# A change to a kernel

A Trainium2 kernel in raw Bass. Each change is traced through the code before it is run; then its result is given, and at the end why.

## The inputs

From the reference program:

~~~python
D_MODEL = 1024
BATCH = 1
SEQ = 256
DEPTH = 2
HEAD_DIM = 64
BRANCH_DIM = 512
CONV_CH = BRANCH_DIM
CONV_K = 3
ATT_HEADS = BRANCH_DIM // HEAD_DIM
ATT_DIM = ATT_HEADS * HEAD_DIM
RWKV_HEADS = BRANCH_DIM // HEAD_DIM
RWKV_DIM = RWKV_HEADS * HEAD_DIM
DECAY_LORA = 64
AAA_LORA = 64
GATE_LORA = 128
N_BRANCH = 3
MIX_DIM = CONV_CH + ATT_DIM + RWKV_DIM
MOBA_BLOCK = 256
MOBA_TOPK = 3
MOBA_Q_CHUNK = 32
ROPE_THETA = 10000.0
D_FF = 2816
N_EXPERTS = 8
EXPERT_TOPK = 2
MOE_ROWS = 256
LN_EPS = 1e-5
GN_EPS = 64e-5
DN_ALPHA = (2 * DEPTH) ** 0.25
DN_BETA = (8 * DEPTH) ** -0.25
N_DENSE = (DEPTH + 1) // 2
N_MOE = DEPTH // 2
IN_SPLITS = [CONV_CH] * 3 + [ATT_DIM] * 3 + [RWKV_DIM] * 3 + [DECAY_LORA, AAA_LORA, GATE_LORA] + [D_MODEL] * N_BRANCH
P_TOTAL = sum(IN_SPLITS)
SHIFT_DIM = 3 * RWKV_DIM + DECAY_LORA + AAA_LORA + GATE_LORA
kernel_name = "hybrid_conv_moba_rwkv7_deepnorm_moe"
_drawn_inputs = setup_inputs
def setup_inputs(seed: int = 0) -> dict:
    key = jax.random.key(seed)
    ks = jax.random.split(key, 32)
    n = lambda i, shape, s: jax.random.normal(ks[i], shape, jnp.float32) * s
    L = DEPTH
    return {
        "x": n(0, (BATCH, SEQ, D_MODEL), 1.0),
        "w_in": n(1, (L, D_MODEL, P_TOTAL), D_MODEL ** -0.5),
        "conv_w": n(2, (L, CONV_K, CONV_CH), CONV_K ** -0.5),
        "shift_mu": jax.random.uniform(ks[3], (L, SHIFT_DIM), jnp.float32),
        "decay_w0": jax.random.uniform(ks[4], (L, RWKV_DIM), jnp.float32, -4.0, 0.5),
        "decay_w2": n(5, (L, DECAY_LORA, RWKV_DIM), 0.1 * DECAY_LORA ** -0.5),
        "aaa_a0": n(6, (L, RWKV_DIM), 0.1),
        "aaa_w2": n(7, (L, AAA_LORA, RWKV_DIM), AAA_LORA ** -0.5),
        "gate_w2": n(8, (L, GATE_LORA, RWKV_DIM), GATE_LORA ** -0.5),
        "k_k": 1.0 + n(9, (L, RWKV_DIM), 0.1),
        "k_a": 1.0 + n(10, (L, RWKV_DIM), 0.1),
        "r_k": n(11, (L, RWKV_HEADS, HEAD_DIM), 0.1),
        "gn_g": 1.0 + n(12, (L, RWKV_DIM), 0.1),
        "gn_b": n(13, (L, RWKV_DIM), 0.02),
        "w_branch": n(14, (L, MIX_DIM, D_MODEL), BRANCH_DIM ** -0.5),
        "w_out": n(15, (L, D_MODEL, D_MODEL), D_MODEL ** -0.5 * DN_BETA),
        "ln1_g": 1.0 + n(16, (L, D_MODEL), 0.1),
        "ln1_b": n(17, (L, D_MODEL), 0.02),
        "ln2_g": 1.0 + n(18, (L, D_MODEL), 0.1),
        "ln2_b": n(19, (L, D_MODEL), 0.02),
        "ffn_w_gate": n(20, (N_DENSE, D_MODEL, D_FF), D_MODEL ** -0.5),
        "ffn_w_up": n(21, (N_DENSE, D_MODEL, D_FF), D_MODEL ** -0.5),
        "ffn_w_down": n(22, (N_DENSE, D_FF, D_MODEL), D_FF ** -0.5 * DN_BETA),
        "router_w": n(23, (N_MOE, D_MODEL, N_EXPERTS), D_MODEL ** -0.5),
        "moe_w_gate": n(24, (N_MOE, N_EXPERTS, D_MODEL, D_FF), D_MODEL ** -0.5),
        "moe_w_up": n(25, (N_MOE, N_EXPERTS, D_MODEL, D_FF), D_MODEL ** -0.5),
        "moe_w_down": n(26, (N_MOE, N_EXPERTS, D_FF, D_MODEL), D_FF ** -0.5 * DN_BETA),
    }
def setup_inputs(seed=0):
    import zlib
    import numpy as np
    out = dict(_drawn_inputs(seed))
    spreads = {}
    factors = {'decay_w2': 8.0, 'aaa_a0': 5.771, 'k_k': 8.0, 'k_a': 2.775, 'gn_g': 3.312, 'gn_b': 8.0}
    for name, (base, spread) in spreads.items():
        noise = np.random.default_rng([zlib.crc32(name.encode()), seed]).standard_normal(out[name].shape)
        drawn = base * np.exp(spread * noise) if base else spread * noise
        out[name] = __import__('jax').numpy.asarray(drawn.astype(out[name].dtype))
    for name, factor in factors.items():
        out[name] = (out[name] * factor).astype(out[name].dtype)
    return out
~~~

## The kernel

This version passes the check below. Parts that the changes do not touch are left out, as marked.

~~~python
import math
from contextlib import ExitStack
import numpy as np
import concourse.bass as bass
from concourse import mybir
F32 = mybir.dt.float32
F32R = mybir.dt.float32r
I32 = mybir.dt.int32
U32 = mybir.dt.uint32
ALU = mybir.AluOpType
ACT = mybir.ActivationFunctionType
AX = mybir.AxisListType
P = 128
T = 256
D = 1024
KD = D // P
NT = T // P
L = 2
HD = 64
BR = 512
# ... lines 21 to 23 left out
NE = 8
# ... lines 25 to 31 left out
C_ID, C_BLK, C_ROT, C_SI, C_LEV = 0, P, 2 * P, 3 * P, 5 * P
C_COS = C_LEV + LEVELS * P
C_SIN = C_COS + T
C_END = C_SIN + T
E_ONE, E_IOTA, E_I8, E_END = 0, P, 3 * P, 3 * P + NE
R_TOP, R_EXP, R_IDX, R_GATE, R_ONE, R_TWO, R_MASK, R_POS, R_SUM, R_END = 0, 8, 10, 12, 16, 24, 32, 40, 48, 56
PAR, NPAR = {}, 0
# ... lines 39 to 43 left out
SEGMENTS = (("lora", 4608, 1, 1), ("rkv", 3072, 6, 6), ("conv", 0, 6, 6), ("gate0", 4864, 4, 4), ("branch0", 0, 2, 4),
# ... lines 45 to 48 left out
MIX_UNITS = sum(s[2] for s in SEGMENTS)
MIX_JOBS = sum(s[3] for s in SEGMENTS)
# ... lines 51 to 56 left out
def layer_unit(l):
    return l * (MIX_UNITS + FFN_UNITS)
# ... lines 59 to 91 left out
def trunk(nc, x, x_t, w_in, w_branch, w_out, w2, gate_w2, par, const, const_att, const_moe, ln_gb,
          router, ffn_gate, ffn_up, ffn_down, moe_gate, moe_up, moe_down, out):
    ctx = ExitStack()
    with ctx:
        place = {"at": -(-nc.sbuf_base // 64) * 64}
        def sb_at(name, shape, offset, dt=F32):
            return nc.alloc_sbuf_tensor_at(name, shape, dt, offset=offset)
# ... lines 99 to 111 left out
        xtok = sb_at("xtok", [P, NT, D], xtok_at)
        cst = sb("cst", [P, C_END])
        prm = sb("prm", [P, L, NPAR])
        small = sb("small", [P, 128])
        w2_s = sb("w2_s", [P, 2, BR])
        gw2_s = sb("gw2_s", [P, BR])
        arena = place["at"]
        rkvl = sb("rkvl", [P, 14, T])
        share = sb("share", [P, 12, T])
        sgate = sb("sgate", [P, KD, T])
        t1, t2, t3, t4, t6, td = (sb(f"t_{n}", [P, 2, T]) for n in ("a", "r", "k", "g", "b", "d"))
        ar = sb("ar", [P, 4, 2, 2, P])
        sc_at = place["at"]
# ... lines 125 to 128 left out
        vtok = sb("vtok", [P, NT, 2 * P])
        bktok = sb("bktok", [P, 2, 2 * P])
        g_s = u_s = sb("gu_s", [P, 4, HD])
# ... lines 132 to 138 stand in the diff
        vatt = sb("vatt", [P, NT, BR])
        cat = sb("cat", [P, 3 * P])
        assert place["at"] <= end_of_sbuf
        place["at"] = arena
        xf = sb("xf", [P, KD, T])
        facc = sb("facc", [P, NT, D])
        y_sb = sb("y_sb", [P, D])
# ... lines 146 to 149 left out
        selgt = sb("selgt", [P, T])
        cmo = sb("cmo", [P, E_END])
        rt_s = sb("rt_s", [P, KD, NE])
        route = sb("route", [P, NT, R_END])
        idx = sb("idx", [P, NT, 8], U32)
        flag = sb("flag", [P, 2], I32)
        posm = sb("posm", [P, NT, NE])
        gsel = sb("gsel", [P, NT, NE])
        assert place["at"] <= sc_at
        gb = sb_at("gb", [P, 2, D], sc_at)
        W = [nc.alloc_psum_tensor(f"W{i}", [P, 512], F32) for i in range(3)]
        Y = [nc.alloc_psum_tensor(f"Y{i}", [P, 512], F32) for i in range(4)]
        E = nc.alloc_psum_tensor("E", [P, 512], F32)
        spill = nc.dram_tensor("x_spill", (T, D), F32, kind="Internal").ap()
        ident = cst[:, C_ID:C_ID + P]
# ... lines 165 to 176 left out
        S = {}
        def sem(name):
            if name not in S:
                S[name] = ctx.enter_context(nc.semaphore(name))
            return S[name]
# ... lines 182 to 190 left out
            def link(ins):
                n[0] += 1
                ins.then_inc(s, 1)
                eng.wait_ge(s, n[0])
# ... lines 195 to 197 left out
        def _(sp):
            def load(u, i, first, second):
                if u >= 3:
# ... lines 201 to 203 left out
                    sp.wait_ge(hi_done, split)
                    sp.wait_ge(lo_pool, split)
                    if u - 3 >= DVE_U0 or u == 3:
                        sp.wait_ge(lo_dve, split_dve)
                sp.dma_start(*first).then_inc(raw_full[u % 3], 16)
                sp.dma_start(*second).then_inc(raw_full[u % 3], 16)
# ... lines 210 to 213 left out
            def load_gate_up(u, i, wg, wu, row, col):
                d = raw[u % 3][:].rearrange("p (k c) -> p k c", k=KD)
                g, v = (w[bass.ds(row, D), bass.ds(col, P)].rearrange("(k p) c -> p k c", p=P) for w in (wg, wu))
# ... lines 217 to 222 left out
            def pair_loads(u, i, wg, wu, wd, row_in, row_hid):
                with sp.Fori(1, NPAIR) as j:
# ... lines 225 to 228 left out
            for k in range(4):
                c = slice(2 * k, 2 * k + 2)
                sp.dma_start(xf[:, c, :], x_t[:, c, :]).then_inc(sem(f"x_full{k}"), 16)
# ... lines 232 to 240 stand in the diff
                    elif kind.startswith("branch"):
                        for q in range(n):
                            load_rows(u + q, 0, w_branch[l, :, q * 512:(q + 1) * 512], where * BR, BT)
                    elif n % 3 == 0 and u >= 3:
                        with sp.Fori(0, n // 3) as i:
                            for s in range(3):
                                load_cols(u + s, i, w_in[l], where + 256 * s + 768 * i)
# ... lines 248 to 253 stand in the diff
                    load_gate_up(u + 1, 0, ffn_gate, ffn_up, 0, P)
                    pair_loads(u, 0, ffn_gate, ffn_up, ffn_down, 0, 0)
            def expert_loads(u):
                def first_pair(v, i, row):
                    load_gate_up(v, i, moe_gate, moe_up, row, 0)
                    load_gate_up(v + 1, i, moe_gate, moe_up, row, P)
                first_pair(u, 0, 0)
                with sp.Fori(0, NE - 1) as e:
                    pair_loads(u, NPAIR * e, moe_gate, moe_up, moe_down, D * e, DFF * e)
                    first_pair(u + 3, NPAIR * e + NPAIR - 1, D * e + D)
                pair_loads(u, NPAIR * (NE - 1), moe_gate, moe_up, moe_down, D * (NE - 1), DFF * (NE - 1))
            expert_loads(MOE_U0)
            sp.wait_ge(sem("flag_ready"), 1)
            with sp.If(sp.value_load(flag[0:1, 0:1], min_val=0, max_val=1)):
                expert_loads(END_U)
            for t in range(NT):
                sp.wait_ge(sem("out_ready"), t + 1)
                sp.dma_start(out[t * P:(t + 1) * P, :], xtok[:, t, :]).then_inc(sem("out_stored"), 16)
            sp.wait_ge(sem("out_stored"), 16 * NT)
        @block.tensor
        def _(pe):
# ... lines 275 to 330 left out
            def units(l, kind, a, b):
                u0, j0 = layer_unit(l) + UNIT0[kind], l * MIX_JOBS + JOB0[kind]
                if kind == "out":
                    for q in range(a, b):
                        out_unit(l, q, u0 + q).then_inc(w_used, 1)
# ... lines 336 to 341 left out
            def transpose(out_ap, in_ap):
                return nc.tensor.transpose(out_ap, in_ap, ident)
# ... lines 344 to 348 left out
            def lora_w(l, p):
                n = 2 * l + p
                if n == 0:
                    pe.wait_ge(sem("cst_full"), 16)
                if p == 0:
                    pe.wait_ge(sem("w2_full"), 16 * (l + 1))
# ... lines 355 to 456 left out
            def finish(l, p):
# ... lines 458 to 461 left out
                pe.wait_ge(sem("gw2_full"), 16 * (l + 1))
# ... lines 463 to 516 left out
                            last.then_inc(sem("xnt_done"), 1)
# ... lines 518 to 552 left out
            def first_pair(u, i, g, nt, fresh=None):
                gate_up(u, i, (0, 2 * g), nt, fresh)
                gate_up(u + 1, i, (1, 2 * g + 1), nt)
# ... lines 556 to 562 left out
            def middle_pairs(u, i, g, nt, n=None, follow=False):
                if n is None:
                    pair(u, i, g, nt, 1)
                    with pe.Fori(2, NPAIR) as j:
                        pair(u, i, g, nt, j)
                    return
                pair(u, i, g, nt, 1, lambda: pe.wait_ge(sem("facc_ready"), n + 1))
                with pe.Fori(2, NPAIR // 2) as j:
                    pair(u, i, g, nt, j)
                if follow:
                    pe.wait_ge(sem("sel_ready"), n + 2)
                    select_rows(0)
                with pe.Fori(NPAIR // 2, NPAIR - 1) as j:
                    pair(u, i, g, nt, j)
                if follow:
                    select_rows(1)
                pair(u, i, g, nt, NPAIR - 1)
# ... lines 580 to 594 left out
            def experts(u, g, q):
# ... lines 596 to 612 left out
                first_pair(u, 0, g, 1)
                with pe.Fori(0, NE - 1) as e:
                    expert(e, True)
                expert(NE - 1, False)
# ... lines 617 to 619 left out
            for l in range(L):
                for name, *args in TIMELINE:
                    if name in handlers:
                        handlers[name](l, *args)
                norm_transposes(2 * l)
                if l == 0:
                    first_pair(MIX_UNITS, 0, 0, NT, 1)
                    middle_pairs(MIX_UNITS, 0, 0, NT)
# ... lines 628 to 638 stand in the diff
            nc.tensor.matmul(Y[0][:, 32:40], strict, m0, start=True, stop=True)
            nc.tensor.matmul(Y[0][:, 40:48], ones, m0, start=True, stop=False)
            nc.tensor.matmul(Y[0][:, 40:48], strict, m1, start=False, stop=True)
            nc.tensor.matmul(Y[0][:, 48:56], ones, m0, start=True, stop=False)
            nc.tensor.matmul(Y[0][:, 48:56], ones, m1, start=False, stop=True).then_inc(sem("place_done"), 1)
            pe.wait_ge(sem("xtok_ready"), 3)
            experts(MOE_U0, NPAIR, 0)
            with pe.If(pe.value_load(flag[0:1, 0:1], min_val=0, max_val=1)):
                experts(END_U, NPAIR * (NE + 1), NE)
        @block.scalar
        def _(act):
            link = chained(act, "act_chain")
            A = nc.scalar.activation
            def split_hi(u, i=0):
                act.wait_ge(raw_full[u % 3], UD * (u // 3 + 1 + i))
                if u >= 3:
                    act.wait_ge(w_used, u - 2 + 3 * i)
                A(w_hi[u % 3][:], raw[u % 3][:], ACT.Copy).then_inc(hi_done, 1)
            def out_of_bank(kind, q, u, j):
                act.wait_ge(w_used, u + 1)
                dst = {"lora": rkvl[:, 12:14, :], "rkv": rkvl[:, 2 * q:2 * q + 2, :], "conv": share[:, 2 * q:2 * q + 2, :],
                       "qkv": share[:, 2 * q:2 * q + 2, :]}.get(kind, sgate[:, (2 * q) % KD:(2 * q) % KD + 2, :])
                A(dst, tiles(W[j % 3][:]), ACT.Sigmoid if kind.startswith("gate") else ACT.Copy)\
                    .then_inc(bank_free[j % 3], 1)
            def units(l, kind, a, b):
                u0, j0 = layer_unit(l) + UNIT0[kind], l * MIX_JOBS + JOB0[kind]
                if kind == "qkv":
                    act.wait_ge(sem("o_hi_ready"), 3 * l + 1)
                    act.wait_ge(sem("o_lo_ready"), 3 * l + 1)
                if kind in ("gate1", "gate2"):
                    wait_jobs(act, l * MIX_JOBS + JOB0[f"branch{int(kind[-1]) - 1}"] + 4)
                if kind == "out" or kind.startswith("branch"):
                    for q in range(a, b):
# ... lines 672 to 679 stand in the diff
                A(rkvl[:, 13, :], rkvl[:, 13, :], ACT.Sigmoid).then_inc(sem("lora_in_ready"), 1)
            def rate_w(l, p):
                n = 2 * l + p
                act.wait_ge(sem("lora_done"), 2 * n + 1)
                if n == 0:
                    act.wait_ge(sem("prm_full"), 16)
                if n:
                    act.wait_ge(sem("decayed_ready"), n)
                for m in range(2):
                    last = A(t1[:, m, :], tiles(E[:])[:, m, :], ACT.Sigmoid, bias=par_col(l, "w0", 2 * p + m))
                last.then_inc(sem("rate_w_ready"), 1)
            def rate_a(l, p):
                act.wait_ge(sem("lora_done"), 2 * (2 * l + p) + 2)
                for m in range(2):
                    last = A(t4[:, m, :], tiles(E[:])[:, m, :], ACT.Sigmoid, bias=par_col(l, "a0", 2 * p + m))
                last.then_inc(sem("rates_ready"), 1)
            def exps(l, p):
                n = 2 * l + p
                act.wait_ge(sem("decay_ready"), n + 1)
                A(t1[:], t1[:], ACT.Exp, scale=-KAPPA)
                A(t3[:], t2[:], ACT.Exp, scale=KAPPA).then_inc(sem("act_t3"), 1)
                act.wait_ge(sem("act_t3"), n + 1)
                A(t2[:], t2[:], ACT.Exp, scale=-KAPPA)
                A(state_decay[p], state_decay[p], ACT.Exp, scale=-KAPPA).then_inc(sem("exp_ready"), 1)
            def knorm(l, p):
                act.wait_ge(sem("ss_done"), 2 * l + p + 1)
                A(td[:].rearrange("p m t -> p (m t)"), E[:], ACT.Sqrt).then_inc(sem("knorm_ready"), 1)
            def tok(l, p):
                act.wait_ge(sem("tok_done"), 2 * l + p + 1)
                A(vtok[:].rearrange("p c v -> p (c v)"), E[:], ACT.Copy)
                A(bktok[:].rearrange("p c v -> p (c v)"), Y[0][:], ACT.Copy).then_inc(sem("tok_ready"), 1)
            def copy_x(n, v):
                at = 2 * (LEVELS - 1) * n + 2 * v
                for c in range(NT):
                    act.wait_ge(sem("x_done"), at + c + 1)
                    A(xm[:, 4 * c:4 * c + 4, :], tiles(Y[c][:], 4), ACT.Copy).then_inc(sem("x_ready"), 1)
            def invert(l, p):
                copy_x(2 * l + p, 0)
            def level(l, p, v):
                n = 2 * l + p
                at = 2 * (LEVELS - 1) * n + 2 * (v - 1)
                for c in range(NT):
                    act.wait_ge(sem("mx_done"), at + c + 1)
                    A(mt[:, 4 * c:4 * c + 4, :], tiles(Y[c][:], 4), ACT.Copy).then_inc(sem("mx_ready"), 1)
# ... lines 724 to 730 left out
            def heads(l):
                act.wait_ge(sem("pass_done"), 2 * l + 2)
                act.dma_start(cat[:], const_att).then_inc(sem("cat_full"), 16)
                if l == 0:
                    act.dma_start(w2_s[:], w2[1]).then_inc(sem("w2_full"), 16)
                    act.dma_start(gw2_s[:], gate_w2[1]).then_inc(sem("gw2_full"), 16)
# ... lines 737 to 753 left out
            def probs_t(l):
                for h in range(8):
                    act.wait_ge(sem("pt_done"), 8 * l + h + 1)
                    A(pr[:, h, :, :].rearrange("p s q -> p (s q)"), Y[h % 3][:, 0:3 * P], ACT.Copy).then_inc(sem("pt_ready"), 1)
            def att_out(l):
                act.wait_ge(w_used, layer_unit(l) + UNIT0["branch1"] + 2)
                act.wait_ge(sem("att_done"), 2 * l + 1)
                A(o_hi[:, 0:2, :], tiles(E[:]), ACT.Copy).then_inc(sem("o_half_ready"), 1)
                act.wait_ge(sem("att_done"), 2 * l + 2)
                A(o_hi[:, 2:4, :], tiles(Y[3][:]), ACT.Copy).then_inc(sem("o_hi_ready"), 1)
                act.wait_ge(sem("o_lo_ready"), 3 * l + 3)
                act.dma_start(gb[:], ln_gb[2 * l]).then_inc(sem("gb_full"), 16)
            def osplit(l, b):
                src = share if b == 0 else rkvl
# ... lines 768 to 771 left out
                act.wait_ge(w_used, layer_unit(l) + (UNIT0["branch0"] + 2 if b else 0))
                A(o_hi[:], src[:, 0:BT, :], ACT.Copy).then_inc(sem("o_hi_ready"), 1)
            def msplit(l, half):
                for q in (2 * half, 2 * half + 1):
                    act.wait_ge(sem("gated"), 8 * l + 4 + q + 1)
                    c = slice(2 * q, 2 * q + 2)
                    A(x_hi[:, c, :], merged[:, c, :], ACT.Copy).then_inc(sem("mhi_ready"), 1)
# ... lines 779 to 782 left out
                if l:
                    act.wait_ge(sem("spilled"), 16)
                act.dma_start(xtok[:], (spill if l else x).rearrange("(n p) d -> p n d", p=P)).then_inc(sem("xres_full"), 16)
                if l:
                    act.dma_start(cmo[:], const_moe).then_inc(sem("cmo_full"), 16)
                    act.dma_start(rt_s[:], router).then_inc(sem("cmo_full"), 16)
            def ln_scale(m):
                for t in range(NT):
                    act.wait_ge(sem("ln_var_ready"), NT * m + t + 1)
                    A(small[:, 50 + t:51 + t], small[:, 81 + 2 * t:82 + 2 * t], ACT.Sqrt, bias=small[:, 9:10])\
                        .then_inc(sem("ln_sd_ready"), 1)
            def ln_split(m):
                for k in range(4):
                    act.wait_ge(sem("xf_ready"), 4 * m + k + 1)
                    A(x_hi[:, 2 * k:2 * k + 2, :], xf[:, 2 * k:2 * k + 2, :], ACT.Copy).then_inc(sem("x_hi_ready"), 1)
            def silu(f, nt, used):
# ... lines 799 to 801 left out
                    act.wait_ge(sem("hid_ready"), f - 1)
                A(sil[:, odd, 0:nt, :], tiles(W[odd][:])[:, 0:nt, 0:P], ACT.Silu).then_inc(sem("silu_ready"), 1)
            def hid_hi(g, nt, used):
# ... lines 805 to 812 stand in the diff
            def pair(u, i, g, nt, j, ahead):
                v, w = u + 3 * (i + j - 1), i + j - 1
                split_hi(u + 4, w)
                silu((0, 2 * (g + j)), nt, v + 3)
                hid_hi(g + j - 1, nt, v + 2)
                split_hi(u + 5, w)
                silu((1, 2 * (g + j) + 1), nt, v + 4)
                if ahead:
                    split_hi(u + 6, w)
            def middle_pairs(u, i, g, nt, ahead=True):
                with act.Fori(1, NPAIR if ahead else NPAIR - 1) as j:
                    pair(u, i, g, nt, j, True)
                if not ahead:
                    pair(u, i, g, nt, NPAIR - 1, False)
            def rows_hi(n):
                act.wait_ge(sem("rows_done"), 2 * n + 2)
                for s in range(2):
                    last = A(x_hi[:, 4 * s:4 * s + 4, 0:P], tiles(Y[2 + s][:], 4), ACT.Copy)
                last.then_inc(sem("rows_hi"), 1)
            def last_down(u, i, g, nt, ahead=True, n=None):
# ... lines 833 to 836 left out
                if ahead and n is not None:
                    rows_hi(n + 1)
                if ahead:
                    split_hi(u + 4, i + NPAIR - 1)
            def experts(u, g, q, cold):
                def expert(e, follow):
                    n = q + e
                    middle_pairs(u, NPAIR * e, g + NPAIR * e, 1, follow)
                    last_down(u, NPAIR * e, g + NPAIR * e, 1, follow, n)
                    act.wait_ge(w_used, u + FFN_UNITS * (e + 1))
                    for h in range(2):
                        last = A(y_sb[:, h * 512:(h + 1) * 512], Y[h][:], ACT.Copy)
                    last.then_inc(sem("yrows_ready"), 1)
                    if follow:
                        first_pair(u + FFN_UNITS, NPAIR * e, g + NPAIR * e + NPAIR, 1)
                if cold:
                    split_hi(u)
                    split_hi(u + 1)
                rows_hi(q)
                first_pair(u, 0, g, 1)
# ... lines 857 to 892 stand in the diff
            act.dma_start(gb[:], ln_gb[3]).then_inc(sem("gb_full"), 16)
            experts(MOE_U0, NPAIR, 0, False)
            act.wait_ge(sem("flag_ready"), 1)
            with act.If(act.value_load(flag[0:1, 0:1], min_val=0, max_val=1)):
                experts(END_U, NPAIR * (NE + 1), NE, True)
            ln_scale(3)
        @block.gpsimd
        def _(pool):
            link = chained(pool, "pool_chain")
            def split_lo(u, i=0):
                pool.wait_ge(hi_done, u + 1 + 3 * i)
                c = slice(UN - POOL_MOE if u >= DVE_U0 or u == 0 else 0, UN)
                nc.gpsimd.tensor_tensor(w_lo[u % 3][:, c], raw[u % 3][:, c], w_hi[u % 3][:, c].bitcast(F32), ALU.subtract)\
                    .then_inc(lo_pool, 1)
# ... lines 907 to 921 stand in the diff
                        split_lo(u + 4 + s, i + j - 1)
                if ahead:
# ... lines 924 to 927 left out
            def experts(u, cold):
                for s in range(0 if cold else 2, 4):
                    split_lo(u + s)
                with pool.Fori(0, NE - 1) as e:
# ... lines 932 to 934 left out
                ffn(u, NPAIR * (NE - 1), False)
            nc.gpsimd.memset(small[:], 0.0).then_inc(sem("pool_zero"), 1)
            pool.wait_ge(sem("pool_zero"), 1)
            link(nc.gpsimd.memset(small[:, 8:9], GN_EPS))
            nc.gpsimd.memset(small[:, 9:10], LN_EPS).then_inc(sem("eps_ready"), 1)
            split_lo(0)
            split_lo(1)
            nc.gpsimd.memset(ar[:], 0.0).then_inc(sem("ar_zero"), 1)
            for l in range(L):
# ... lines 944 to 955 stand in the diff
                experts(END_U, True)
        @block.vector
        def _(dve):
# ... lines 959 to 963 left out
            def split_lo(u, i=0):
                dve.wait_ge(hi_done, u + 1 + 3 * i)
                c = slice(0, UN - POOL_MOE)
                V.tensor_tensor(w_lo[u % 3][:, c], raw[u % 3][:, c], w_hi[u % 3][:, c].bitcast(F32), ALU.subtract)\
                    .then_inc(lo_dve, 1)
            def units(l, kind, a, b):
                u0, j0 = layer_unit(l) + UNIT0[kind], l * MIX_JOBS + JOB0[kind]
                for q in range(a, b):
                    if u0 + q + 2 >= DVE_U0:
                        split_lo(u0 + q + 2)
                    if kind.startswith("branch"):
                        gate_unit(l, int(kind[-1]), q, u0 + q, j0 + 2 * q)
            def gate_unit(l, b, q, u, j):
                if q == 0:
                    wait_jobs(dve, l * MIX_JOBS + JOB0[f"branch{b}"])
                    if b == 0 and l:
                        dve.wait_ge(sem("spilled"), 16)
# ... lines 981 to 993 left out
            def shift(l, q):
                wait_jobs(dve, l * MIX_JOBS + (JOB0["lora"] if q == 6 else JOB0["rkv"] + q) + 1)
# ... lines 996 to 1062 left out
            def decayed(l, p):
# ... lines 1064 to 1067 left out
                for s, src in ((0, t1), (1, t2)):
                    for h in range(2):
                        rows = slice(h * HD, (h + 1) * HD)
                        last = V.tensor_copy(arv[rows, :, h, :, s, :], src[rows].rearrange("p m (c t) -> p m c t", c=NT))
# ... lines 1072 to 1075 left out
                mark(V.tensor_tensor(rkvl[:, 2 * p:2 * p + 2, :], tiles(Y[3][:]), rkvl[:, 8 + 2 * p:10 + 2 * p, :], ALU.mult),
                     "bonus_ready", n + 1)
            def mask_level(n, v, c):
# ... lines 1079 to 1084 stand in the diff
                    mark(V.tensor_tensor(sc[:, u].rearrange("p (b s) t -> p b (s t)", b=2), tiles(Y[(1 + u) % 4][:]), si, ALU.mult),
                         "score_ready", 8 * n + u + 1)
            def invert(l, p):
                n = 2 * l + p
                for c in range(NT):
                    link(mask_level(n, 0, c))
                    mark(V.tensor_tensor(xt[:, 4 * c:4 * c + 4, :], mt[:, 4 * c:4 * c + 4, :],
                                         ident.unsqueeze(1).to_broadcast([P, 4, P]), ALU.add),
# ... lines 1093 to 1095 left out
            def level(l, p, v):
                n = 2 * l + p
                for c in range(NT):
                    dve.wait_ge(sem("dxt_done"), 2 * (LEVELS - 1) * n + 2 * (v - 1) + c + 1)
                    mark(V.tensor_tensor(xt[:, 4 * c:4 * c + 4, :], xt[:, 4 * c:4 * c + 4, :], tiles(Y[2 + c][:], 4), ALU.add),
# ... lines 1101 to 1132 left out
            def rope(l, s):
                src = share[:, 2 * s:2 * s + 2, :]
# ... lines 1135 to 1169 left out
            def osplit(l, b):
                dve.wait_ge(sem("o_hi_ready"), 3 * l + b + 1)
                V.tensor_tensor(o_lo[:], (rkvl if b else share)[:, 0:BT, :], o_hi[:].bitcast(F32), ALU.subtract)\
                    .then_inc(sem("o_lo_ready"), 1)
            def msplit(l, half):
                for q in (2 * half, 2 * half + 1):
                    dve.wait_ge(sem("mhi_ready"), 4 * l + q + 1)
                    c = slice(2 * q, 2 * q + 2)
                    V.tensor_tensor(x_lo[:, c, :], merged[:, c, :], x_hi[:, c, :].bitcast(F32), ALU.subtract)\
                        .then_inc(sem("mlo_ready"), 1)
            def layer_norm(m, src, added=None, used=0):
                def moments(t, h):
                    if added and h == 0:
# ... lines 1183 to 1186 left out
                    part = src[:, t, h * 512:(h + 1) * 512]
                    if added:
                        link(V.scalar_tensor_tensor(part, part, ALPHA, added(t, h), ALU.mult, ALU.add))
                    link(V.bn_stats(small[:, 56 + 12 * t + 6 * h:62 + 12 * t + 6 * h], part))
# ... lines 1191 to 1197 stand in the diff
                                         small[:, 54 + t:55 + t], ALU.subtract, ALU.mult), "xn_ready", NT * m + t + 1)
                moments(0, 0)
                moments(0, 1)
# ... lines 1201 to 1204 left out
            def feature_major(m, l, which):
                def lo(k):
                    dve.wait_ge(sem("x_hi_ready"), 4 * (m + 1) + k + 1)
                    c = slice(2 * k, 2 * k + 2)
                    V.tensor_tensor(x_lo[:, c, :], xf[:, c, :], x_hi[:, c, :].bitcast(F32), ALU.subtract)\
                        .then_inc(sem("x_lo_ready"), 1)
                split = m < 2
                for k in range(4):
                    dve.wait_ge(sem("xnt_done"), 4 * m + k + 1)
                    for kk in (2 * k, 2 * k + 1):
                        last = V.tensor_scalar(xf[:, kk, :], tiles(NB[k][:])[:, kk % 2, :], par_col(l, f"ln{which}_g", kk),
                                               par_col(l, f"ln{which}_b", kk), ALU.mult, ALU.add)
# ... lines 1217 to 1228 left out
            def hid_lo(g, nt):
                dve.wait_ge(sem("hhi_ready"), g + 1)
                V.tensor_tensor(o_lo[:, 0:2, 0:nt * P], tiles(W[2][:])[:, :, 0:nt * P],
                                o_hi[:, 0:2, 0:nt * P].bitcast(F32), ALU.subtract).then_inc(sem("hlo_ready"), 1)
# ... lines 1233 to 1235 left out
            def first_pair(u, i, g, nt):
                expert_lo(u + 2, i, nt)
                hidden((0, 2 * g), nt, g)
                expert_lo(u + 3, i, nt)
                hidden((1, 2 * g + 1), nt, g)
# ... lines 1241 to 1248 left out
            def middle_pairs(u, i, g, nt, ahead=True, e=None, choose=None):
                start = 1
                if e is not None:
                    pair(u, i, g, nt, 1, True)
                    choose(e, ahead)
                    start = 2
                with dve.Fori(start, NPAIR if ahead else NPAIR - 1) as j:
                    pair(u, i, g, nt, j, True)
                if not ahead:
                    pair(u, i, g, nt, NPAIR - 1, False)
            def rows_lo(n):
                dve.wait_ge(sem("rows_hi"), n + 1)
                for s in range(2):
                    c = slice(4 * s, 4 * s + 4)
                    last = V.tensor_tensor(x_lo[:, c, 0:P], tiles(Y[2 + s][:], 4), x_hi[:, c, 0:P].bitcast(F32), ALU.subtract)
                last.then_inc(sem("rows_ready"), 1)
            def last_down(u, i, g, nt, ahead=True, n=None):
                hid_lo(g + NPAIR - 1, nt)
                if ahead and n is not None:
                    rows_lo(n + 1)
                if ahead:
                    expert_lo(u + 4, i + NPAIR - 1, nt)
            def routing():
                dve.wait_ge(sem("logits_done"), 1)
                i8 = cmo[:, E_I8:E_I8 + NE].unsqueeze(1).to_broadcast([P, NT, NE])
                def cols(a, n=NE):
                    return route[:, :, a:a + n]
# ... lines 1276 to 1285 stand in the diff
                V.tensor_tensor(cols(R_ONE), i8, each(R_IDX), ALU.is_equal)
                link(V.tensor_tensor(cols(R_TWO), i8, each(R_IDX + 1), ALU.is_equal))
                mark(V.tensor_tensor(cols(R_MASK), cols(R_ONE), cols(R_TWO), ALU.add), "mask_ready", 1)
                dve.wait_ge(sem("gexp_ready"), 1)
                link(V.tensor_scalar(cols(R_GATE, 1), cols(R_EXP, 1), 1.0, None, ALU.add))
                link(V.reciprocal(cols(R_GATE, 1), cols(R_GATE, 1)))
# ... lines 1292 to 1294 left out
                V.tensor_tensor(gsel[:], cols(R_ONE), cols(R_TWO), ALU.add)
                dve.wait_ge(sem("place_done"), 1)
                place = Y[0][:, 32:48].rearrange("p (t e) -> p t e", t=NT)
                link(V.scalar_tensor_tensor(cols(R_POS), place, 1.0, cols(R_MASK), ALU.add, ALU.mult))
                link(V.tensor_scalar(posm[:], cols(R_POS), -1.0, None, ALU.add))
                link(V.reduce_max(small[:, 48:49], Y[0][:, 48:56], AX.X))
                mark(V.tensor_scalar(flag[:, 0:1], small[:, 48:49], P + 0.5, None, ALU.is_gt), "flag_ready", 1)
            def experts(u, g, q, chunk, cold):
# ... lines 1303 to 1330 left out
                if not cold:
                    dve.wait_ge(sem("xtok_ready"), 3)
# ... lines 1333 to 1344 left out
            dve.wait_ge(sem("prm_full"), 16)
            handlers = {"units": units, "shift": shift, "conv": conv, "decay": decay, "ksq": ksq, "kk": kk, "prep": prep,
                        "decayed": decayed, "bonus": bonus, "scores": scores, "invert": invert, "level": level, "chain": chain,
                        "finish": finish, "rope": rope, "heads": heads, "att_scores": att_scores, "softmax": softmax,
                        "att_out": att_out, "osplit": osplit, "msplit": msplit}
            for l in range(L):
                for name, *args in TIMELINE:
                    if name in handlers:
                        handlers[name](l, *args)
                dve.wait_ge(sem("xres_full"), 16 * (l + 1))
                layer_norm(2 * l, xtok, lambda t, h: Y[2 * t + h][:], layer_unit(l) + MIX_UNITS)
                feature_major(2 * l, l, 1)
                if l == 0:
                    first_pair(MIX_UNITS, 0, 0, NT)
                    middle_pairs(MIX_UNITS, 0, 0, NT)
                    last_down(MIX_UNITS, 0, 0, NT)
                    dve.wait_ge(sem("xtok_ready"), 1)
                    layer_norm(1, xtok, lambda t, h: Y[2 * t + h][:], layer_unit(1))
                    feature_major(1, 0, 2)
            routing()
            experts(MOE_U0, NPAIR, 0, 0, False)
# ... lines 1366 to 1376 stand in the diff
    levels = [((i >> v) % 2 == 0) & ((j >> v) == (i >> v) + 1) for v in range(LEVELS)]
    general = np.concatenate([i == j, (i // HD) == (j // HD), rot, i < j, i <= j] + levels, 1)
    half = HD // 2
    inv = np.float32(10000.0) ** (-np.arange(half, dtype=np.float32) / np.float32(half))
    ang = (np.arange(T, dtype=np.float32)[None, :] * inv[:, None]).astype(np.float32)
# ... lines 1382 to 1385 left out
    moe = np.concatenate([np.ones((P, P)), row, row[:, :NE]], 1)
    return [np.ascontiguousarray(c, dtype=np.float32) for c in (general, att, moe)]
def kernel(**inputs):
# ... lines 1389 to 1394 left out
    par = np.concatenate([columns(v) for v in (
        a["shift_mu"], a["decay_w0"], a["aaa_a0"], a["k_k"], a["k_a"], a["r_k"], a["gn_g"], a["gn_b"],
        conv[:, 0], conv[:, 1], conv[:, 2], a["ln1_g"], a["ln1_b"], a["ln2_g"], a["ln2_b"])], 2).transpose(1, 0, 2)
    w2 = np.zeros((L, P, 2, BR), np.float32)
# ... lines 1399 to 1418 left out
~~~

## The check

Each version is built for the chip and then run in the instruction-level simulator with its race detector on. The run must end, and the outputs must be finite and agree with the reference within bounds. A version can fail by a data race, a semaphore race, a deadlock, NaN or inf, wrong values, a read of memory that it has not written, or a refusal by the build. The simulator fills memory that was never written with NaN and refuses most reads of bytes that still belong to an earlier tile.

## Change 1, to the kernel above

~~~diff
--- before.py
+++ after.py
@@ -132,7 +132,7 @@
         s_s = sb("s_s", [P, 2, P])
         assert place["at"] <= nc.sbuf_usable_end, (place["at"], nc.sbuf_usable_end)
         end_of_sbuf = place["at"]
-        dsh = sb_at("dsh", [P, 14, T], sc_at)
+        dsh = sb_at("dsh", [P, 14, T], sc_at + 4 * 2 * D)
         place["at"] = sc_at
         qp = sb("qp", [P, 8, T])
         pr = sb("pr", [P, 8, 3, P])
@@ -232,9 +232,6 @@
             for l in range(L):
                 for kind, where, n, _ in SEGMENTS:
                     u = layer_unit(l) + UNIT0[kind]
-                    if l == 0 and kind == "rkv":
-                        sp.dma_start(prm[:], par).then_inc(sem("prm_full"), 16)
-                        sp.dma_start(cst[:], const).then_inc(sem("cst_full"), 16)
                     if kind == "out":
                         for q in range(n):
                             load_rows(u + q, 0, w_out[l], 256 * q)
@@ -248,6 +245,9 @@
                     else:
                         for q in range(n):
                             load_cols(u + q, 0, w_in[l], where + 256 * q)
+                            if u + q == 1:
+                                sp.dma_start(prm[:], par).then_inc(sem("prm_full"), 16)
+                                sp.dma_start(cst[:], const).then_inc(sem("cst_full"), 16)
                 u = layer_unit(l) + MIX_UNITS
                 if l == 0:
                     load_gate_up(u, 0, ffn_gate, ffn_up, 0, 0)
@@ -628,11 +628,14 @@
                     last_down(MIX_UNITS, 0, 0, NT)
                     norm_transposes(1)
             pe.wait_ge(sem("cmo_full"), 32)
-            pe.wait_ge(sem("xf_ready"), 12)
+            for k in range(KD):
+                if k % 2 == 0:
+                    pe.wait_ge(sem("xf_ready"), 9 + k // 2)
+                last = nc.tensor.matmul(Y[0][0:NE, 0:T], rt_s[:, k, :], xf[:, k, :], start=k == 0, stop=k == KD - 1)
+            last.then_inc(sem("router_done"), 1)
+            pe.wait_ge(sem("router_ready"), 1)
             for t in range(NT):
-                for k in range(KD):
-                    last = nc.tensor.matmul(Y[0][:, t * NE:(t + 1) * NE], xf[:, k, t * P:(t + 1) * P], rt_s[:, k, :],
-                                            start=k == 0, stop=k == KD - 1)
+                last = nc.tensor.transpose(Y[1][:, t * NE:(t + 1) * NE], selgt[0:NE, t * P:(t + 1) * P], ident[0:NE, 0:NE])
             last.then_inc(sem("logits_done"), 1)
             pe.wait_ge(sem("mask_ready"), 1)
             ones, m0, m1 = cmo[:, E_ONE:E_ONE + P], route[:, 0, R_MASK:R_MASK + NE], route[:, 1, R_MASK:R_MASK + NE]
@@ -672,8 +675,13 @@
                         split_hi(u0 + q + 2)
                     return
                 for q in range(a, b):
-                    split_hi(u0 + q + 2)
+                    if kind != "lora" or l == 0:
+                        split_hi(u0 + q + 2)
                     out_of_bank(kind, q, u0 + q, j0 + q)
+            def spill_stream(l):
+                if l:
+                    act.wait_ge(sem("xtok_ready"), 2)
+                    act.dma_start(spill.rearrange("(n p) d -> p n d", p=P), xtok[:]).then_inc(sem("spilled"), 16)
             def lora_in(l):
                 act.wait_ge(sem("lora_shifted"), l + 1)
                 link(A(rkvl[0:64, 12, :], rkvl[0:64, 12, :], ACT.Tanh))
@@ -805,8 +813,9 @@
                 act.wait_ge(sem("ht_done"), g + 1)
                 act.wait_ge(w_used, used)
                 A(o_hi[:, 0:2, 0:nt * P], tiles(W[2][:])[:, :, 0:nt * P], ACT.Copy).then_inc(sem("hhi_ready"), 1)
-            def first_pair(u, i, g, nt):
-                split_hi(u + 2, i)
+            def first_pair(u, i, g, nt, ahead=False):
+                if not ahead:
+                    split_hi(u + 2, i)
                 silu((0, 2 * g), nt, u + 1 + 3 * i)
                 split_hi(u + 3, i)
                 silu((1, 2 * g + 1), nt, u + 2 + 3 * i)
@@ -857,36 +866,37 @@
                 with act.Fori(0, NE - 1) as e:
                     expert(e, True)
                 expert(NE - 1, False)
-            act.dma_start(w2_s[:], w2[0]).then_inc(sem("w2_full"), 16)
-            act.dma_start(gw2_s[:], gate_w2[0]).then_inc(sem("gw2_full"), 16)
             act.wait_ge(sem("eps_ready"), 1)
             for k in range(4):
                 c = slice(2 * k, 2 * k + 2)
                 act.wait_ge(sem(f"x_full{k}"), 16)
                 A(x_hi[:, c, :], xf[:, c, :], ACT.Copy).then_inc(sem("x_hi_ready"), 1)
+            act.dma_start(w2_s[:], w2[0]).then_inc(sem("w2_full"), 16)
+            act.dma_start(gw2_s[:], gate_w2[0]).then_inc(sem("gw2_full"), 16)
             split_hi(0)
             split_hi(1)
             handlers = {"units": units, "lora_in": lora_in, "rate_w": rate_w, "rate_a": rate_a, "exps": exps,
                         "knorm": knorm, "tok": tok, "invert": invert, "level": level, "finish": finish,
                         "heads": heads, "softmax": softmax, "probs_t": probs_t, "att_out": att_out,
-                        "osplit": osplit, "msplit": msplit}
+                        "osplit": osplit, "msplit": msplit, "spill": spill_stream}
             for l in range(L):
                 for name, *args in TIMELINE:
                     if name in handlers:
                         handlers[name](l, *args)
                 ln_scale(2 * l)
                 if l == 0:
+                    split_hi(MIX_UNITS + 2)
                     ln_split(0)
+                    first_pair(MIX_UNITS, 0, 0, NT, True)
+                    middle_pairs(MIX_UNITS, 0, 0, NT)
                     act.wait_ge(sem("xtok_ready"), 1)
                     act.dma_start(gb[:], ln_gb[1]).then_inc(sem("gb_full"), 16)
-                    first_pair(MIX_UNITS, 0, 0, NT)
-                    middle_pairs(MIX_UNITS, 0, 0, NT)
                     last_down(MIX_UNITS, 0, 0, NT)
                     ln_scale(1)
+                    split_hi(layer_unit(1) + 2)
                     ln_split(1)
-                    act.wait_ge(sem("xtok_ready"), 2)
-                    act.dma_start(spill.rearrange("(n p) d -> p n d", p=P), xtok[:]).then_inc(sem("spilled"), 16)
-            act.wait_ge(sem("logits_done"), 1)
+            act.wait_ge(sem("router_done"), 1)
+            A(selgt[0:NE, :], Y[0][0:NE, 0:T], ACT.Copy).then_inc(sem("router_ready"), 1)
             act.wait_ge(sem("top_ready"), 1)
             A(route[:, :, R_EXP:R_EXP + 1], route[:, :, R_EXP:R_EXP + 1], ACT.Exp).then_inc(sem("gexp_ready"), 1)
             act.wait_ge(sem("xtok_ready"), 3)
@@ -907,15 +917,15 @@
             def units(l, kind, a, b):
                 for q in range(a, b):
                     split_lo(layer_unit(l) + UNIT0[kind] + q + 2)
-            def scale_xtok(m):
+            def scale_xtok(m, t):
                 pool.wait_ge(sem("gb_full"), 16 * (m + 1))
                 pool.wait_ge(sem("xnt_done"), 4 * (m + 1))
-                for s, op in ((0, ALU.mult), (1, ALU.add)):
-                    for t in range(NT):
-                        last = nc.gpsimd.tensor_tensor(xtok[:, t, :], xtok[:, t, :], gb[:, s, :], op)
-                        if s == 0 or t == 0:
-                            link(last)
-                last.then_inc(sem("xtok_ready"), 1)
+                link(nc.gpsimd.tensor_tensor(xtok[:, t, :], xtok[:, t, :], gb[:, 0, :], ALU.mult))
+                last = nc.gpsimd.tensor_tensor(xtok[:, t, :], xtok[:, t, :], gb[:, 1, :], ALU.add)
+                if t == NT - 1:
+                    last.then_inc(sem("xtok_ready"), 1)
+                else:
+                    link(last)
             def ffn(u, i, ahead=True):
                 with pool.Fori(1, NPAIR if ahead else NPAIR - 1) as j:
                     for s in range(3):
@@ -944,12 +954,19 @@
                 for name, *args in TIMELINE:
                     if name == "units":
                         units(l, *args)
-                scale_xtok(2 * l)
+                        if l and args[0] == "lora":
+                            scale_xtok(1, 0)
+                        if l and args[:2] == ["rkv", 0]:
+                            scale_xtok(1, 1)
                 if l == 0:
                     split_lo(MIX_UNITS + 2)
+                    scale_xtok(0, 0)
                     split_lo(MIX_UNITS + 3)
+                    scale_xtok(0, 1)
                     ffn(MIX_UNITS, 0)
-                    scale_xtok(1)
+                else:
+                    scale_xtok(2, 0)
+                    scale_xtok(2, 1)
             experts(MOE_U0, False)
             pool.wait_ge(sem("flag_ready"), 1)
             with pool.If(pool.value_load(flag[0:1, 0:1], min_val=0, max_val=1)):
@@ -1079,6 +1096,8 @@
                 return V.tensor_tensor(mt[:, 4 * c:4 * c + 4, :], sc[:, 4 * c:4 * c + 4, 0, :], level_mask(v), ALU.mult)
             def scores(l, p):
                 n = 2 * l + p
+                if n == 2:
+                    dve.wait_ge(sem("xtok_ready"), 2)
                 si = cst[:, C_SI:C_SI + 2 * P].unsqueeze(1).to_broadcast([P, 2, 2 * P])
                 for u in range(8):
                     dve.wait_ge(sem("score_done"), 8 * n + u + 1)
@@ -1191,7 +1210,18 @@
                     if h:
                         mark(V.bn_aggr(small[:, 80 + 2 * t:82 + 2 * t], small[:, 56 + 12 * t:68 + 12 * t]),
                              "ln_var_ready", NT * m + t + 1)
+                def finish_out(t):
+                    x_t = xtok[:, t, :]
+                    link(V.scalar_tensor_tensor(x_t, src[:, t, :], small[:, 80 + 2 * t:81 + 2 * t], gb[:, 0, :],
+                                                ALU.subtract, ALU.mult))
+                    dve.wait_ge(sem("ln_sd_ready"), NT * m + t + 1)
+                    link(V.reciprocal(small[:, 54 + t:55 + t], small[:, 50 + t:51 + t]))
+                    V.scalar_tensor_tensor(x_t, x_t, small[:, 54 + t:55 + t], gb[:, 1, :], ALU.mult, ALU.add)\
+                        .then_inc(sem("out_ready"), 1)
                 def normalise(t):
+                    if not added:
+                        finish_out(t)
+                        return
                     dve.wait_ge(sem("ln_sd_ready"), NT * m + t + 1)
                     link(V.reciprocal(small[:, 54 + t:55 + t], small[:, 50 + t:51 + t]))
                     mark(V.tensor_scalar(xtok[:, t, :], src[:, t, :], small[:, 80 + 2 * t:81 + 2 * t],
@@ -1276,10 +1306,10 @@
                 def each(a):
                     return cols(a, 1).to_broadcast([P, NT, NE])
                 for t in range(NT):
-                    last = V.max(route[:, t, R_TOP:R_TOP + 8], Y[0][:, t * NE:(t + 1) * NE])
+                    last = V.max(route[:, t, R_TOP:R_TOP + 8], Y[1][:, t * NE:(t + 1) * NE])
                 link(last)
                 for t in range(NT):
-                    last = V.max_index(idx[:, t, :], route[:, t, R_TOP:R_TOP + 8], Y[0][:, t * NE:(t + 1) * NE])
+                    last = V.max_index(idx[:, t, :], route[:, t, R_TOP:R_TOP + 8], Y[1][:, t * NE:(t + 1) * NE])
                 V.tensor_tensor(cols(R_EXP, 1), cols(R_TOP + 1, 1), cols(R_TOP, 1), ALU.subtract).then_inc(sem("top_ready"), 1)
                 dve.wait_ge(sem("top_ready"), 1)
                 link(V.tensor_copy(cols(R_IDX, 2), idx[:, :, 0:2]))
@@ -1366,11 +1396,8 @@
             with dve.If(dve.value_load(flag[0:1, 0:1], min_val=0, max_val=1)):
                 experts(END_U, NPAIR * (NE + 1), NE, 1, True)
             link(V.engine_nop())
+            dve.wait_ge(sem("gb_full"), 64)
             layer_norm(3, facc)
-            dve.wait_ge(sem("gb_full"), 64)
-            for t in range(NT):
-                link(V.tensor_tensor(xtok[:, t, :], xtok[:, t, :], gb[:, 0, :], ALU.mult))
-                V.tensor_tensor(xtok[:, t, :], xtok[:, t, :], gb[:, 1, :], ALU.add).then_inc(sem("out_ready"), 1)
 def constants():
     i, j = np.arange(P)[:, None], np.arange(P)[None, :]
     rot = np.where((j % HD < HD // 2) & (i == j + HD // 2), -1.0, 0.0) + np.where((j % HD >= HD // 2) & (i == j - HD // 2), 1.0, 0.0)
~~~

### Trace

1. The hunks in order.
   - `dsh` moves up 8192 bytes per partition.
   - SP's `prm`/`cst` loads move behind unit 1.
   - The router writes `Y[0][0:NE, 0:T]`, ACT copies it to `selgt`, and PE transposes it into `Y[1]` (`router_done`, `router_ready`).
   - ACT `units` skips the lora split for l = 1. `spill_stream` is registered under the key `"spill"`.
   - `first_pair` gains `ahead`. The w2 loads move later, `split_hi` calls move earlier, and the `gb` load moves behind `middle_pairs`. The unconditional spill DMA is removed.
   - Pool's `scale_xtok` is split by t. `scores` waits `xtok_ready` 2.
   - `finish_out` replaces the final normalise. `routing` reads `Y[1]`, and the `gb_full` 64 wait moves up.

2. `dsh`: `gb` covers `sc_at` to +8192 (2·1024·4). `dsh` now covers +8192 to +22528 (14·256·4 more). The attention set `qp`+`pr`+`vatt`+`cat` takes 8192+12288+4096+1536 = 26112 and is asserted within `end_of_sbuf`, so `dsh` fits. Pool may now read `gb` while layer 1 shifts write `dsh`, since the ranges are disjoint. The score tile region over `gb` is covered at n = 2 by `dve.wait_ge(sem("xtok_ready"), 2)`, which follows the last `gb` read of `scale_xtok(1, 1)`. The declarations at 125–128 are left out.

3. Loads: lora is u = 0. rkv is u = 1 with n = 6, and `u >= 3` is false there, so it takes the `else` branch. At q = 0, `u + q == 1` fires exactly once. `cst_full` and `prm_full` still reach 16, and PE, ACT and DVE keep their waits. The w2 loads still increment `w2_full` and `gw2_full`, which PE awaits.

4. Split order: `out` leaves units MIX_UNITS and +1 split. ACT then splits +2 explicitly, `first_pair(..., True)` skips it and splits +3. In the dense block the final pair splits the unit at layer_unit(1) and `last_down` the one at +1. The explicit `split_hi(layer_unit(1) + 2)` replaces the one lora unit's skipped split. `hi_done` therefore still counts units in order, and Pool's `split_lo` waits match. The MoE call uses the default `ahead=False`, so its unit +2 is split once.

5. `scale_xtok`: m = 0 increments `xtok_ready` once at t = 1, before Pool's `ffn`. ACT's later wait for 1 precedes the overwrite of `gb`, and `last_down` does not block Pool from getting there. m = 1 runs behind the lora and rkv-0 splits; `args` is a list, so `args[:2] == ["rkv", 0]` compares properly. m = 2 gives `xtok_ready` 3. The multiply is linked before the add.

6. Router: `rt_s[:, k, :]` is [128, 8] and `xf[:, k, :]` is [128, 256], so the output is 8 partitions by 256 columns, within a bank. Waits 9 to 12 follow k. Could `Y[0]` still be an `NB` bank under a DVE read? The `NB` list is left out, so no finding rests on it. ACT reads after `router_done`, PE transposes [8,128] to [128,8] after `router_ready`, and DVE reads `Y[1]` after `logits_done`. The later placement matmuls wait for `mask_ready`, so ACT's read of `Y[0]` is finished.

7. `finish_out`: (facc − mean)·g, then ·rstd + b, equals the old result. Its first operation reads the `bn_aggr` output without `ln_sd_ready`. The Trainium skill's page on the Vector engine warns that DVE program order does not protect such a read. `mark` receives the expected count, which only a wait would need, but its body is left out. `gb_full` 64 is awaited beforehand, and `out_ready` still rises twice.

8. Spill: what issues the DMA now? The removed lines were `act.wait_ge(sem("xtok_ready"), 2)` and the `spill` store with `.then_inc(sem("spilled"), 16)`. The only replacement is `spill_stream`, called by `for name, *args in TIMELINE: if name in handlers`. It runs only if TIMELINE holds an entry named `"spill"`. The diff adds none, and no hunk lies before line 132, where TIMELINE is defined at module level. The old ACT handlers had no such key and the printed DVE dictionary has none, so no printed consumer gave the old list a reason to carry it. TIMELINE itself is left out.

9. Following that without an entry: in layer 1, DVE's `gate_unit` with b = 0 and q = 0 reaches `dve.wait_ge(sem("spilled"), 16)`. `spilled` stays at 0, because the only printed increment is in the uncalled function. Gating stops, so ACT's `msplit` wait on `gated` never completes, and its own `spilled` wait could not be met either. SP and PE then stall on units that are never consumed. The silent `if name in handlers` test gives no build error.

10. Weighing: the moved buffer, router, splits and final normalise close on printed lines or on small unseen helpers. The dispatch of the spill does not close: a new timeline name appears with no timeline edit, while an unconditional producer has been removed. If the unseen list lacks the name, the stop is certain on every schedule. The forecast is a hang in layer 1 at the `spilled` wait, with real doubt because TIMELINE is not printed.

Verdict before the run: it deadlocks (chance of passing: 45 in 100).

### Result

The version passed the check.

## Why change 1 passed

A near version failed with a data race:

~~~text
RaceCondition: Single-core race (core 0)
WRITE(dsh_87) without proper synchronization with prior op READ(gb_107) which is Pool instruction #94, but this WRITE is only synchronized with Pool instructions through #89.
Prior Instruction I-10524 :  PL TensorTensor wait:S[xnt_done]>=8 out=[dt.float32@xtok_63_set+1024:[[2048, 128], [1, 1024]]] in=[dt.float32@xtok_63_set+1024:[[2048, 128], [1, 1024]], dt.float32@gb_107_set:[[2048, 128], [1, 1024]]] op=AluOpType.mult  update:S[pool_chain]++1
[cut]
~~~

From that version to this one:

~~~diff
--- before.py
+++ after.py
@@ -133,5 +133,5 @@
         assert place["at"] <= nc.sbuf_usable_end, (place["at"], nc.sbuf_usable_end)
         end_of_sbuf = place["at"]
-        dsh = sb_at("dsh", [P, 14, T], sc_at)
+        dsh = sb_at("dsh", [P, 14, T], sc_at + 4 * 2 * D)
         place["at"] = sc_at
         qp = sb("qp", [P, 8, T])
@@ -1097,4 +1097,6 @@
             def scores(l, p):
                 n = 2 * l + p
+                if n == 2:
+                    dve.wait_ge(sem("xtok_ready"), 2)
                 si = cst[:, C_SI:C_SI + 2 * P].unsqueeze(1).to_broadcast([P, 2, 2 * P])
                 for u in range(8):
~~~

The riskiest place is layer 1's start, where Pool may still read `gb` while DVE writes `dsh`. In the near version both began at `sc_at`. Its message names that pair: a `dsh` write against Pool #94's read of `gb`, ordered only through #89. The `xtok` offset +1024 and `xnt_done` >= 8 mark #94 as the multiply of `scale_xtok(1, 1)`.

This version moves the buffer: `gb` takes 2·1024·4 = 8192 bytes from `sc_at`, and `dsh` with 14·256·4 = 14336 bytes runs from +8192 to +22528. That lies inside the 26112 bytes of `qp`, `pr`, `vatt` and `cat`, asserted against `end_of_sbuf`. The deciding rule comes from the message: a write needs synchronisation with an earlier read of the same bytes.

The second hunk, `dve.wait_ge(sem("xtok_ready"), 2)` at n = 2, guards later tiles there, likely those of `scores`, whose declarations are left out. The value 2 arrives with the final add of `scale_xtok(1, 1)`, which follows its linked multiply. The wait's separate effect is not run.

In the original kernel ACT waited for `xtok_ready` 2 before layer 1 and only then evacuated the lora bank, for which `shift` waits through `wait_jobs`. That order protected `dsh` at `sc_at`; this change removes it.

The trace in hindsight. Step 8 went wrong. It read "The diff adds none" as a sign that TIMELINE has no `"spill"` entry, and step 9 built the hang on that. A diff shows only what differs: an entry present in both versions does not appear in it. Step 10 repeats the error with "a new timeline name": the diff shows only the handler key to be new.

The printed loops showed that such an entry could sit there unnoticed. ACT runs `if name in handlers`, DVE the same, and Pool tests `name == "units"`, so a name without a handler is skipped silently. The remark that no printed consumer gave the old list a reason to carry the name was no evidence of absence. The run ended and passed, so `spilled` was evidently served; the entry itself is not printed.

Step 2 had already found the real risk and closed it with the disjoint ranges and the `scores` wait. It did not name what had ordered the overlap before, the ACT wait for `xtok_ready` 2 ahead of layer 1, which the change moves into `spill_stream`. The second suspicion, step 7's read of the mean, raised no race in the passing run; that settles nothing for the chip.

To carry over. When a change lets one engine's reads of a buffer run past a phase boundary, list every tile laid over the same bytes and find either disjoint offsets or a wait for the last read. An entry missing from a diff is not shown to be missing from the code.
